# A change to a kernel

A Trainium2 kernel in raw Bass. Each change is traced through the code before it is run; then its result is given, and at the end why.

## The inputs

From the reference program:

~~~python
D_MODEL = 1024
BATCH = 1
SEQ = 256
DEPTH = 1
D_MIX = D_MODEL
HEAD_DIM = 64
D_ATTN = D_MIX // 2
N_Q_HEADS = D_ATTN // HEAD_DIM
N_KV_HEADS = 2
Q_PER_KV = N_Q_HEADS // N_KV_HEADS
WINDOW = 128
BLOCK = WINDOW
D_SSM = D_MIX - D_ATTN
SSM_GROUP = 16
N_SSM_GROUPS = D_SSM // SSM_GROUP
STATE = 64
D_KV = N_KV_HEADS * HEAD_DIM
D_IN = D_ATTN + 2 * D_KV + D_SSM
D_FF = ((8 * D_MODEL // 3 + 127) // 128) * 128
N_MOD = 9
EPS = 1e-6
DEPTH_2 = 2
RMS_EPS = 1e-6
D_FF_2 = 2816
MACARON_WEIGHT = 0.5
N_EVEN = (DEPTH_2 + 1) // 2
N_ODD = DEPTH_2 // 2
POOL_WIDTH = D_MODEL // 2
POOL_GROUPS = 4
POOL_GROUP_DIM = POOL_WIDTH // POOL_GROUPS
POOL_WINDOWS = (2, 4, 8, 16)
HYENA_WIDTH = D_MODEL // 2
HYENA_ORDER = 2
HYENA_SHORT_CONV = 3
HYENA_POS_DIM = 33
HYENA_FILTER_HIDDEN = 64
HYENA_FAST_DECAY_PCT = 0.3
HYENA_SLOW_DECAY_PCT = 1.5
HYENA_DECAY_TARGET = 1e-2
EVEN_IN_WIDTH = POOL_WIDTH + (HYENA_ORDER + 1) * HYENA_WIDTH
EVEN_OUT_WIDTH = POOL_WIDTH + HYENA_WIDTH
def setup_inputs(seed=0):
    out = dict(first_inputs(seed))
    for name, value in second_inputs(seed + 1).items():
        if name != "x":
            out[name + "_2"] = value
    return out
def setup_inputs(seed=0):
    import zlib
    import numpy as np
    out = dict(_drawn_inputs(seed))
    spreads = {}
    factors = {'g_pre_ff1': 3.622,
     'g_post_ff1': 4.798,
     'ssm_a_re': 8.0,
     'ssm_log_step': 2.886,
     'ssm_b_re': 3.159,
     'ssm_b_im': 3.277,
     'ssm_c_re': 3.066,
     'ssm_c_im': 3.217,
     'ssm_b_glu': 8.0,
     'g_attn_out': 2.694,
     'g_ssm_out': 3.086,
     'g_pre_ff2': 3.872,
     'g_post_ff2': 5.959,
     'pool_scale_2': 3.084,
     'mla_q_norm_g_2': 8.0,
     'mla_kv_norm_g_2': 8.0}
    for name, (base, spread) in spreads.items():
        noise = np.random.default_rng([zlib.crc32(name.encode()), seed]).standard_normal(out[name].shape)
        drawn = base * np.exp(spread * noise) if base else spread * noise
        out[name] = __import__('jax').numpy.asarray(drawn.astype(out[name].dtype))
    for name, factor in factors.items():
        out[name] = (out[name] * factor).astype(out[name].dtype)
    return out
~~~

## The kernel

This version passes the check below. Parts that the changes do not touch are left out, as marked.

~~~python
import math
from contextlib import ExitStack
import numpy as np
import concourse.bass as bass
from concourse import mybir
F32 = mybir.dt.float32
F32R = mybir.dt.float32r
I32 = mybir.dt.int32
ALU = mybir.AluOpType
ACT = mybir.ActivationFunctionType
AX = mybir.AxisListType
P = 128
D = 1024
KT = D // P
SEQ = 256
MT = SEQ // P
FF = 2816
FT = FF // P
# ... lines 19 to 21 left out
HEADS, HD = 8, 64
# ... lines 23 to 27 left out
ADA_MIDDLE = (2, 3, 4, 6, 7)
ADA_FIRST = 2 * KT
ADA_GATE_1 = ADA_FIRST + len(ADA_MIDDLE) * KT
ADA_GATE_2 = ADA_GATE_1 + KT
# ... lines 32 to 35 left out
STAGES = [("ffn", 0), ("mix1", 0), ("ffn", 1), ("ffn", 2), ("mix2", 0), ("ffn", 3),
          ("ffn", 4), ("mix3", 0), ("ffn", 5)]
SIZE = {"ffn": FFN_PANELS, "mix1": MIX1_PANELS, "mix2": MIX2_PANELS, "mix3": MIX3_PANELS}
FIRST = {}
# ... lines 40 to 43 left out
COLS = {}
# ... lines 45 to 49 left out
    COLS[_name] = (_w, _n)
    _w += _n
N_COLS = _w
MAGIC = 12582912.0
TWO_PI = 2.0 * math.pi
TWO_PI_HI = 6.28125
TWO_PI_LO = TWO_PI - TWO_PI_HI
LN2_HI = 0.693359375
LN2_LO = math.log(2.0) - LN2_HI
PI_BELOW = 3.1415925
def build_program(nc, panels, ada, cols, rows, sinks, ssm_mats, skip, tables, pool_mats, rope, near,
                  pool_w, decay, mlp_w, feats, x_in, out, spectrum, last_stage):
    ctx = ExitStack()
    with ctx:
# ... lines 64 to 67 left out
        X = sb("X", [P, MT, D])
# ... lines 69 to 75 left out
        C = sb("C", [P, N_COLS])
        ident = sb("ident", [P, P])
        ones = sb("ones", [P, P])
        mods = sb("mods", [P, 6, KT])
        pre_scale = sb("pre_scale", [P, 3, KT])
        stat = sb("stat", [P, 64])
# ... lines 82 to 84 left out
        def region(at, *shape):
            size = int(np.prod(shape))
            assert at + size <= ARENA, (at, shape)
            v = arena[:, at:at + size]
            if len(shape) == 2:
                return v.rearrange("p (a b) -> p a b", b=shape[1])
            if len(shape) == 3:
                return v.rearrange("p (a b c) -> p a b c", b=shape[1], c=shape[2])
            return v
        gated_sum = region(0, MT, D)
# ... lines 95 to 101 stand in the diff
        ada_ring = region(6144, ADA_RING, D)
        gate_row = region(11264, D)
# ... lines 104 to 116 left out
        def col(name, i=0, n=1):
            at, _ = COLS[name]
            return C[:, at + i:at + i + n]
        bank = [ctx.enter_context(nc.psum_tensor(f"bank{i}", [P, 512], F32)) for i in range(8)]
# ... lines 121 to 125 left out
        ada_used = sem("ada_used")
# ... lines 127 to 150 left out
        def act_panels(act, first, n):
            for g in range(first, min(first + n, TOTAL)):
                split_hi(act, g)
        def dve_panels(dve, first, n):
            for g in range(first, min(first + n, TOTAL)):
                split_lo(dve, g)
# ... lines 157 to 207 left out
        diag_done = sem("diag_done")
        turned = sem("turned")
# ... lines 210 to 212 left out
        SS, RS, RSS, RRS = 0, 4, 6, 10
        MINUS_HALF = 60
        diag = sb("diag", [P, MT, P])
# ... lines 216 to 226 left out
        def norm_scalars(n):
            if n in (0, 1, 2):
                return pre_scale[:, n, :], mods[:, 2 * n, :]
            at, _ = COLS["norm_g"]
            return C[:, at + (n - 3) * KT:at + (n - 2) * KT], None
        def mean_square(act, q, source, at):
            return act.activation(squares[:, q, :], source, ACT.Square, scale=D ** -0.5,
                                  accum_out=stat[:, at + q:at + q + 1])
        def quarter(q):
# ... lines 236 to 242 stand in the diff
                    act.wait_ge(x_done, 4 * (n - 1) + i + 1)
                mean_square(act, q, X[:, q // 2, quarter(q)], SS).then_inc(square_done, 1)
        def turned_out(n, k):
            b, half = (4 + k % 4, k // 4) if plain(n) else (4 + k // 2, k % 2)
            return bank[b][:, half * SEQ:(half + 1) * SEQ]
        def of_channel(n, k):
            return KT * n + (k if plain(n) else k | 1) + 1
        def norm_act_rest(act, n):
            sc, sh = norm_scalars(n)
            for k in range(KT):
                act.wait_ge(turned, of_channel(n, k))
                act.activation(h_hi[:, k, :], turned_out(n, k), ACT.Identity, scale=sc[:, k:k + 1],
                               bias=0.0 if sh is None else sh[:, k:k + 1]).then_inc(h_hi_done, 1)
# ... lines 256 to 284 left out
        def diag_dve(dve, n):
            for m in range(MT):
                dve.wait_ge(rstd_done, 2 * n + m + 1)
                dve.tensor_scalar(diag[:, m, :], ident[:, :], stat[:, RS + m:RS + m + 1], None,
                                  ALU.mult).then_inc(diag_done, 1)
        def half_dve(dve, order):
            order(dve.tensor_scalar(stat[:, HALF_RS:HALF_RS + 2], stat[:, RS:RS + 2], 0.5, None, ALU.mult))
        def low_dve(dve, n, order, lo=0, hi=KT):
            sc, sh = norm_scalars(n)
            for k in range(lo, hi):
# ... lines 295 to 297 left out
                if sh is None:
                    ins = dve.scalar_tensor_tensor(out=h_lo[:, k, :], in0=ps, scalar=sc[:, k:k + 1],
                                                   in1=hi_part, op0=ALU.mult, op1=ALU.subtract)
                else:
                    order(dve.tensor_scalar(h32[:, k, :], ps, sc[:, k:k + 1], sh[:, k:k + 1],
                                            ALU.mult, ALU.add))
                    ins = dve.tensor_tensor(h_lo[:, k, :], h32[:, k, :], hi_part, ALU.subtract)
                ins.then_inc(h_lo_done, 1)
        def added(n, half, m):
            return 4 * (n - 1) + by_quarter(n - 1).index(2 * m + half) + 1
        def turn_pe(pe, n, k, m):
# ... lines 309 to 314 stand in the diff
                    pe.wait_ge(x_done, added(n, 0, m))
# ... lines 316 to 325 left out
                for k in range(4, KT):
                    pe.wait_ge(h_lo_done, KT * n + k + 1)
# ... lines 328 to 340 stand in the diff
        silu_done = sem("silu_done")
# ... lines 342 to 356 left out
        def ffn_pe(pe, n):
            base, s0, at = FIRST[("ffn", n)], FT * n, STAGES.index(("ffn", n))
            def up(f, i=0):
                g = base + max(3 * f - 1, 0)
                if s0 + f >= 2:
                    pe.wait_ge(hidden_done, s0 + f - 1 + 2 * i)
                channel_product(pe, gate_out(at, f), g, i)
                channel_product(pe, up_out(at, f), g + 1, i)
# ... lines 365 to 375 left out
            def down(f, i=0, start=False, stop=False):
                pe.wait_ge(f_lo_done, s0 + f + 1 + 2 * i)
                g = base + (3 * FT - 1 if stop else 3 * f + 4)
                token_product(pe, g, f_hi[:, f % 2, :], f_lo[:, f % 2, :], start, stop, i)
            def tiles(lo, hi):
                with pe.Fori(lo, hi) as i:
                    up(2, i)
                    down(1, i)
                    up(3, i)
                    down(2, i)
# ... lines 386 to 388 left out
            if n == 0:
# ... lines 390 to 393 left out
                tiles(5, 6)
# ... lines 395 to 404 stand in the diff
                return
            f = FT - 2
            up(f)
            down(f - 1)
            up(f + 1)
# ... lines 410 to 416 stand in the diff
                    act.wait_ge(gate_scaled, gates_before(n) + f + 1 + 2 * i)
                    act.activation(ffn_buf[:, f % 2, :], gate_buf[:, f % 2, :],
                                   ACT.Silu).then_inc(silu_done, 1)
                else:
                    act.wait_ge(panel_used, base + (3 * f + 1 if f else 2) + RING * i)
                    act.activation(ffn_buf[:, f % 2, :], gate_out(at, f), ACT.Silu).then_inc(silu_done, 1)
                act.wait_ge(hidden_done, s0 + f + 1 + 2 * i)
                act.activation(f_hi[:, f % 2, :], ffn_buf[:, 2 + f % 2, :],
                               ACT.Copy).then_inc(f_hi_done, 1)
            def tiles(lo, hi):
                with act.Fori(lo, hi) as i:
                    for f in (2, 3):
                        for j in range(3):
# ... lines 430 to 439 stand in the diff
                input_wide_act(act)
                tiles(3, 4)
# ... lines 442 to 444 left out
                tiles(5, 6)
                input_map_act(act, 1)
# ... lines 447 to 452 stand in the diff
                act_panels(act, base + 3 * f + 2, 3)
                hidden(f)
            act_panels(act, base + 3 * FT + 2, 1)
        def ffn_dve(dve, n, order):
            base, s0, at = FIRST[("ffn", n)], FT * n, STAGES.index(("ffn", n))
            def hidden(f, i=0, between=None):
                if plain(at):
                    if f == 0:
                        dve.wait_ge(row_done, rows_before(at) + 1)
                    dve.wait_ge(panel_used, base + (3 * f if f else 2) + RING * i)
# ... lines 463 to 469 left out
                dve.wait_ge(panel_used, base + (3 * f + 1 if f else 2) + RING * i)
                dve.tensor_tensor(ffn_buf[:, 2 + f % 2, :], ffn_buf[:, f % 2, :], up_out(at, f),
                                  ALU.mult).then_inc(hidden_done, 1)
                if between:
                    between()
# ... lines 475 to 481 stand in the diff
                            split_lo(dve, base + 3 * f + 2 + j, i)
                        if middle:
# ... lines 484 to 496 stand in the diff
                tiles(0, KT, middle=True)
# ... lines 498 to 503 left out
                for f in (FT - 2, FT - 1):
# ... lines 505 to 508 left out
                    else:
                        for k in (6, 7):
                            ada_add_gate_1(dve, k)
                        hidden(f)
                dve_panels(dve, base + 3 * FT + 2, 1)
# ... lines 514 to 521 stand in the diff
            for f in (FT - 2, FT - 1):
                dve_panels(dve, base + 3 * f + 2, 3)
# ... lines 524 to 584 left out
        c_ready = sem("c_ready")
        x_loaded = sem("x_loaded")
        small_loaded = sem("small_loaded")
        const_ready = sem("const_ready")
        acc_ready = sem("acc_ready")
        late_loaded = sem("late_loaded")
        gain_loaded = sem("gain_loaded")
        column_sums = sem("column_sums")
        mods_done = sem("mods_done")
        gate_sums = sem("gate_sums")
        c_act = stat[:, 16:16 + KT]
        def ada_multiply_add(dve, a, dst, src, c):
            dve.wait_ge(ada_used, a)
            dve.scalar_tensor_tensor(out=dst, in0=src, scalar=c, in1=dst, op0=ALU.mult,
                                     op1=ALU.add).then_inc(ada_used, 1)
        def ada_add(dve, a, dst):
            slot, k = a % ADA_RING, a % KT
            dve.wait_ge(ada_loaded[slot], 16 * (a // ADA_RING + 1))
            if k == 0:
                dve.tensor_scalar(dst, ada_ring[:, slot, :], c_act[:, 0:1], None,
                                  ALU.mult).then_inc(ada_used, 1)
            else:
                ada_multiply_add(dve, a, dst, ada_ring[:, slot, :], c_act[:, k:k + 1])
# ... lines 608 to 612 left out
        def ada_add_middle(dve, c, i):
# ... lines 614 to 616 left out
            c_k = c_act.rearrange("p (k o) -> p k o", o=1)[:, i, :]
# ... lines 618 to 625 stand in the diff
                mm = pe.matmul(bank[to][:, at + k:at + k + 1], part[:, k * P:(k + 1) * P],
                               ones[:, 0:1], start=True, stop=True)
            return mm
# ... lines 629 to 639 stand in the diff
                                     op1=ALU.mult).then_inc(mods_done, 1)
        def gate_pe(pe, r, part, banks, second_wait=None):
            pe.wait_ge(ada_used, (ADA_GATE_1, ADA_GATE_2, ADA_GATE_2 + KT)[r])
            for half, b in enumerate(banks):
                if half and second_wait:
                    pe.wait_ge(*second_wait)
                pe.matmul(bank[b][:, :], ones[:, :], part[:, half * 512:half * 512 + 512],
                          start=True, stop=True).then_inc(gate_sums, 1)
# ... lines 648 to 654 left out
        def ada_middle_pe(pe):
            pe.wait_ge(ada_used, ADA_GATE_1)
# ... lines 657 to 660 left out
        def ada_middle_dve(dve, order):
# ... lines 662 to 667 left out
            dve.scalar_tensor_tensor(out=pre_scale[:, 2, :], in0=mods[:, 5, :], scalar=1.0,
                                     in1=col("g_pre", 16, 8), op0=ALU.add,
                                     op1=ALU.mult).then_inc(mods_done, 1)
# ... lines 671 to 674 left out
        def load_gain(pool, r):
            pool.dma_start(row_of(r), rows[3 + r:4 + r, :].partition_broadcast(P)).then_inc(
                gain_loaded, 16)
        def ada_middle_pool(pool, order):
            pool.wait_ge(h_lo_done, KT)
            order(pool.memset(acc[:, 1:, :], 0.0))
# ... lines 681 to 693 stand in the diff
# ... lines 694 to 702 left out
        def round_off(dve, order, arg, k, turns, hi, lo):
            order(dve.tensor_scalar(k, arg, turns, MAGIC, ALU.mult, ALU.add))
# ... lines 705 to 714 stand in the diff
            order(dve.tensor_scalar(pr(T1), pr(T1), -126.0, 127.0, ALU.max, ALU.min))
            order(dve.tensor_scalar(pr(DT).bitcast(I32), pr(T1), 127.0, 8388608.0, ALU.add, ALU.mult))
            order(dve.scalar_tensor_tensor(out=pr(DT), in0=pr(T2), scalar=1.0, in1=pr(DT),
                                           op0=ALU.add, op1=ALU.mult))
            order(dve.tensor_tensor(pr(XR), pr(DT), col("a_re", 0, 16), ALU.mult))
            order(dve.tensor_tensor(pr(YI), pr(DT), col("a_im", 0, 16), ALU.mult))
            round_off(dve, order, pr(YI), pr(T1), 1.0 / TWO_PI, TWO_PI_HI, TWO_PI_LO)
            dve.tensor_scalar(pr(YI), pr(YI), PI_BELOW, -PI_BELOW, ALU.min,
                              ALU.max).then_inc(angles_ready, 1)
        def params_rest_dve(dve, order):
# ... lines 725 to 750 left out
        def params_act(act):
            act.wait_ge(angles_ready, 1)
            act.activation(pr(SIN), pr(YI), ACT.Sin).then_inc(angles_done, 1)
            act.activation(pr(SINH), pr(YI), ACT.Sin, scale=0.5).then_inc(angles_done, 1)
        def params_rest_act(act):
            act.activation(pr(TANH), pr(XR), ACT.Tanh, scale=0.5).then_inc(angles_done, 1)
# ... lines 757 to 768 left out
        def power_of(table, part, j):
# ... lines 770 to 776 stand in the diff
# ... lines 777 to 859 left out
        def input_map_act(act, part):
            for r in range(4):
                n = 4 * part + r
                act.wait_ge(map_in_psum, n + 2)
                act.activation(input_map[:, part, 4 * r:4 * r + 4, :].rearrange("p s n -> p (s n)"),
                               bank[6 + n % 2][:, :], ACT.Copy).then_inc(map_evacuated, 1)
# ... lines 866 to 868 left out
        spec_loaded = sem("spec_loaded")
        decay_loaded = sem("decay_loaded")
        mlp_product = sem("mlp_product")
        mlp_arg = sem("mlp_arg")
        mlp_sin = sem("mlp_sin")
        taps_product = sem("taps_product")
        decay_done = sem("decay_done")
        taps_done = sem("taps_done")
        tap_squares = sem("tap_squares")
        tap_sums = sem("tap_sums")
        filter_sums = sem("filter_sums")
        squares_added = sem("squares_added")
        filter_scaled = sem("filter_scaled")
        even_odd = sem("even_odd")
# ... lines 883 to 1045 stand in the diff
        y32 = region(4096, 4, SEQ)
# ... lines 1047 to 1499 left out
        m2_loaded = sem("m2_loaded")
# ... lines 1501 to 1518 left out
        def mix2_loads(pool):
            pool.wait_ge(x_done, 12)
            pool.dma_start(forward, pool_mats[4:6].rearrange("i p m t -> p i m t")).then_inc(m2_loaded, 16)
            pool.dma_start(inverse, pool_mats[6:8].rearrange("i p m t -> p i m t")).then_inc(m2_loaded, 16)
# ... lines 1523 to 1528 stand in the diff
# ... lines 1529 to 2016 left out
        def _(sp):
            def load_panel(g0, i=0):
                slot = g0 % RING
                if g0 >= RING:
                    sp.wait_ge(lo_ready, g0 - (RING - 1) + RING * i)
                sp.dma_start(raw[:, slot, :], panels[g0 + RING * i]).then_inc(raw_loaded[slot], 16)
            def load_ada(a, i=0):
                slot = a % ADA_RING
                if a >= ADA_RING:
# ... lines 2026 to 2031 stand in the diff
            for g in range(8):
# ... lines 2033 to 2056 left out
        def _(pool):
            order = Order(pool, pool_order)
            pool.memset(ones[:, :], 1.0).then_inc(const_ready, 1)
# ... lines 2060 to 2066 stand in the diff
                if kind == "mix1":
# ... lines 2068 to 2079 left out
                if at == 7:
                    pool.dma_start(final_row, rows[6:7, :].partition_broadcast(P)).then_inc(final_loaded, 16)
# ... lines 2082 to 2084 left out
            pool.wait_ge(out_stored, 32)
# ... lines 2086 to 2107 stand in the diff
                    mix2_act(act, order)
# ... lines 2109 to 2112 left out
                norm_act(act, at + 1)
# ... lines 2114 to 2132 stand in the diff
                    ffn_dve(dve, n, order)
                elif kind == "mix1":
# ... lines 2135 to 2142 left out
            for m in range(MT):
                dve.wait_ge(rstd_done, 2 * last + m + 1)
                dve.scalar_tensor_tensor(out=final[:, m, :], in0=X[:, m, :],
                                         scalar=stat[:, RS + m:RS + m + 1], in1=final_row[:, :],
                                         op0=ALU.mult, op1=ALU.mult).then_inc(final_done, 1)
# ... lines 2148 to 2155 stand in the diff
                    ffn_pe(pe, n)
# ... lines 2157 to 2171 left out
        order = [g[0], u[0]]
# ... lines 2173 to 2228 left out
    for (name, v), (key, (_, n)) in zip(parts, COLS.items()):
# ... lines 2230 to 2235 left out
    tiles = lambda m: m.reshape(MT, P, SEQ).transpose(1, 0, 2)
    mats = []
    for w in (2, 4, 8, 16):
        lo = np.clip(t - w // 2, 0, SEQ)
        hi = np.clip(t - w // 2 + w, 0, SEQ)
# ... lines 2241 to 2243 left out
    pool_mats = np.stack([tiles(m) for m in mats]).astype(np.float32)
# ... lines 2245 to 2262 left out
    ada = a["w_ada"][0].reshape(KT, P, 9, D).transpose(2, 0, 1, 3)
    ada = np.concatenate([ada[0], ada[1], ada[list(ADA_MIDDLE)].transpose(1, 0, 2, 3).reshape(-1, P, D),
                          ada[5], ada[8]])
# ... lines 2266 to 2272 left out
    mlp_w = np.zeros((64, 2240), np.float32)
# ... lines 2274 to 2294 left out
    spectrum = nc.dram_tensor("spectrum", (2, P, 4, 512), F32, kind="Internal").ap()
# ... lines 2296 to 2298 left out
~~~

## The check

Each version is built for the chip and then run in the instruction-level simulator with its race detector on. The run must end, and the outputs must be finite and agree with the reference within bounds. A version can fail by a data race, a semaphore race, a deadlock, NaN or inf, wrong values, a read of memory that it has not written, or a refusal by the build. The simulator fills memory that was never written with NaN and refuses most reads of bytes that still belong to an earlier tile. The race detector takes semaphore waits and drains, with what follows from them, as order. Queue order serves between TensorE's matmuls and transposes, except in the row-tile case below; on another engine it does not order a compute instruction's write after an earlier compute instruction's read, whatever the distance. It also counts as data races, when nothing orders them, two engines on one PSUM bank and 32-partition quadrant, reads included; two matmuls from different row tiles of one tiling mode into one bank and quadrant; and two Pool instructions in which different Q7 cores both read or both write the same 16 partitions, the cores being counted from each operand's start partition. A wait on an engine's compute instruction covers its earlier compute instructions. Most reads of SBUF or PSUM bytes last written under another tensor's name are refused, padding included.

## Change 1, to the kernel above

~~~diff
--- before.py
+++ after.py
@@ -95,7 +95,7 @@
         h32 = region(2048, KT, SEQ)
         squares = region(2048, 4, 512)
         acc = region(0, len(ADA_MIDDLE), D)
-        acc0 = region(4096, 2, D)
+        acc0 = region(0, 2, D)
         acc_gate_1 = region(5120, D)
         acc_gate_2 = region(4096, D)
         late_panel = region(5120, D)
@@ -236,7 +236,7 @@
             return slice((q % 2) * 512, (q % 2) * 512 + 512)
         def norm_act_squares(act, n, lo=0, hi=4):
             if n == 0:
-                act.wait_ge(x_loaded, 16)
+                act.wait_ge(x_loaded, 32)
             for i in range(lo, hi):
                 q = by_quarter(n - 1)[i]
                 if n:
@@ -309,6 +309,14 @@
             tr = pe.transpose(turned_out(n, k)[:, m * P:(m + 1) * P], X[:, m, k * P:(k + 1) * P], ident[:, :])
             if m == MT - 1:
                 tr.then_inc(turned, 1)
+        def norm_turn_pe(pe, n):
+            for m in range(MT):
+                pe.wait_ge(diag_done, 2 * n + m + 1)
+                for k in range(KT):
+                    mm = pe.matmul(turned_out(n, k)[:, m * P:(m + 1) * P], X[:, m, k * P:(k + 1) * P],
+                                   diag[:, m, :], start=True, stop=True)
+                    if m == MT - 1:
+                        mm.then_inc(turned, 1)
         def norm_pe(pe, n, first):
             if plain(n):
                 for m in range(MT):
@@ -328,13 +336,8 @@
                     first(k)
                 row_pe(pe, n)
                 return
-            for m in range(MT):
-                pe.wait_ge(diag_done, 2 * n + m + 1)
-                for k in range(KT):
-                    mm = pe.matmul(turned_out(n, k)[:, m * P:(m + 1) * P], X[:, m, k * P:(k + 1) * P],
-                                   diag[:, m, :], start=True, stop=True)
-                    if m == MT - 1:
-                        mm.then_inc(turned, 1)
+            if n:
+                norm_turn_pe(pe, n)
             for k in range(KT):
                 pe.wait_ge(h_lo_done, KT * n + k + 1)
                 first(k)
@@ -395,10 +398,15 @@
                 input_map_pe(pe, 1)
                 tiles(6, FT // 2 - 2)
                 ada_middle_pe(pe)
+            elif n == 1:
+                for f in range(2, FT - 2):
+                    up(f)
+                    down(f - 1)
+                    piece_pe(pe, f)
+                pe.wait_ge(filter_sums, 2)
+                gate_pe(pe, 2, acc_gate_2, (6, 7))
             else:
                 tiles(0, FT // 2 - 2)
-            if n == 1:
-                gate_pe(pe, 2, acc_gate_2, (6, 7))
             if at < PLAIN:
                 tiles(FT // 2 - 2, FT // 2 - 1)
                 down(FT - 1, stop=True)
@@ -410,7 +418,7 @@
             pe.wait_ge(f_lo_done, s0 + f + 1)
             last_two_products(pe, base + 3 * f + 4, (f_hi[:, 0, :], f_lo[:, 0, :]),
                               (f_hi[:, 1, :], f_lo[:, 1, :]), (f_lo_done, s0 + f + 2), by_quarter(at))
-        def ffn_act(act, n):
+        def ffn_act(act, n, order):
             base, s0, at = FIRST[("ffn", n)], FT * n, STAGES.index(("ffn", n))
             def hidden(f, i=0):
                 if plain(at):
@@ -430,10 +438,15 @@
                             split_hi(act, base + 3 * f + 2 + j, i)
                         hidden(f, i)
             act_panels(act, base + 3, 2)
+            if n == 1:
+                load_spectrum(act)
             if plain(at):
                 row_act(act, at)
             hidden(0)
             act_panels(act, base + 5, 3)
+            if n == 0:
+                params_act(act)
+                params_rest_act(act)
             hidden(1)
             if n == 0:
                 tiles(0, 3)
@@ -447,6 +460,12 @@
                 tiles(6, 7)
                 output_map_act(act)
                 tiles(7, FT // 2 - 2)
+            elif n == 1:
+                for f in range(2, FT - 2):
+                    act_panels(act, base + 3 * f + 2, 3)
+                    piece_first_act(act, f - 1)
+                    hidden(f)
+                    piece_act(act, order, f - 1)
             else:
                 tiles(0, FT // 2 - 2)
             for f in (FT - 2, FT - 1):
@@ -475,7 +494,7 @@
                 dve.wait_ge(f_hi_done, s0 + f + 1 + 2 * i)
                 dve.tensor_tensor(f_lo[:, f % 2, :], ffn_buf[:, 2 + f % 2, :],
                                   f_hi[:, f % 2, :].bitcast(F32), ALU.subtract).then_inc(f_lo_done, 1)
-            def tiles(lo, hi, middle=False, late=False):
+            def tiles(lo, hi, middle=False):
                 with dve.Fori(lo, hi) as i:
                     for f in (2, 3):
                         for j in range(3):
@@ -484,13 +503,15 @@
                             hidden(f, i, between=lambda: ada_add_middle(dve, (0, 2)[f - 2], i))
                             for c in ((1,), (3, 4))[f - 2]:
                                 ada_add_middle(dve, c, i)
-                        elif late and f == 3:
-                            hidden(f, i, between=lambda: ada_add_late(dve, i))
                         else:
                             hidden(f, i)
             dve_panels(dve, base + 3, 2)
             hidden(0)
+            if n == 0:
+                params_angle_dve(dve, order)
             dve_panels(dve, base + 5, 3)
+            if n == 0:
+                params_rest_dve(dve, order)
             hidden(1)
             if n == 0:
                 dve.wait_ge(acc_ready, 16)
@@ -514,8 +535,13 @@
                 return
             elif n == 1:
                 dve.wait_ge(acc_ready, 48)
-                tiles(0, KT, late=True)
-                tiles(KT, FT // 2 - 2)
+                for f in range(2, FT - 2):
+                    dve_panels(dve, base + 3 * f + 2, 3)
+                    piece_dve(dve, order, f - 1)
+                    if f % 2 and f < 2 * KT + 2:
+                        hidden(f, between=lambda: ada_add_late(dve, f // 2 - 1))
+                    else:
+                        hidden(f)
                 gate_dve(dve, 2, (6, 7), order)
             else:
                 tiles(0, FT // 2 - 2)
@@ -618,8 +644,7 @@
             ada_multiply_add(dve, a + ADA_RING * i, acc[:, c, :], ada_ring[:, slot, :], c_k)
         def ada_add_late(dve, i):
             dve.wait_ge(late_loaded, 16 + 16 * i)
-            c = c_act.rearrange("p (k o) -> p k o", o=1)
-            ada_multiply_add(dve, ADA_GATE_2 + i, acc_gate_2, late_panel, c[:, i, :])
+            ada_multiply_add(dve, ADA_GATE_2 + i, acc_gate_2, late_panel, c_act[:, i:i + 1])
         def sum_columns(pe, part, to, at):
             mm = None
             for k in range(KT):
@@ -629,11 +654,11 @@
         def ada_first_pe(pe):
             for c in range(2):
                 pe.wait_ge(ada_used, 8 * c + 8)
-                sum_columns(pe, acc0[:, c, :], 7, 8 * c).then_inc(column_sums, 1)
+                sum_columns(pe, acc0[:, c, :], 3, 8 * c).then_inc(column_sums, 1)
         def ada_first_dve(dve, order):
             dve.wait_ge(column_sums, 2)
             for j in range(2):
-                order(dve.tensor_tensor(mods[:, j, :], bank[7][:, 8 * j:8 * j + 8],
+                order(dve.tensor_tensor(mods[:, j, :], bank[3][:, 8 * j:8 * j + 8],
                                         col("b_ada", 8 * j, 8), ALU.add))
             dve.scalar_tensor_tensor(out=pre_scale[:, 0, :], in0=mods[:, 1, :], scalar=1.0,
                                      in1=col("g_pre", 0, 8), op0=ALU.add,
@@ -681,13 +706,28 @@
             start_gate(pool, order, acc[:, 0, :], 0)
         def row_of(r):
             return gate_row_1 if r == 1 else gate_row
+        def load_late(pool, i):
+            pool.wait_ge(ada_used, ADA_GATE_2 + i)
+            pool.dma_start(late_panel, ada[ADA_GATE_2 + i]).then_inc(late_loaded, 16)
         def gate_2_pool(pool, order):
             pool.wait_ge(x_done, 8)
             load_gain(pool, 2)
             start_gate(pool, order, acc_gate_2, 2)
-            with pool.Fori(0, KT) as i:
-                pool.wait_ge(ada_used, ADA_GATE_2 + i)
-                pool.dma_start(late_panel, ada[ADA_GATE_2 + i]).then_inc(late_loaded, 16)
+            for i in range(5):
+                load_late(pool, i)
+            even(pool, 0)
+            add_squares(pool, order, 0)
+            load_late(pool, 5)
+            store(pool, 0)
+            load_late(pool, 6)
+            even(pool, 1)
+            load_late(pool, 7)
+            add_squares(pool, order, 1)
+            store(pool, 1)
+            pool.wait_ge(filter_sums, 2)
+            for o in range(2):
+                f = filter_scale[:, 4 * o:4 * o + 4]
+                pool.tensor_tensor(f, f, stat[:, MINUS_HALF:MINUS_HALF + 4], ALU.pow).then_inc(filter_scaled, 1)
         DT, XR, YI, T0, T1, T2, SIN, SINH, TANH, REC, RAD, EM1, COSM1, COS, LR, LI, CR, CI, INV = range(19)
         angles_ready = sem("angles_ready")
         angles_done = sem("angles_done")
@@ -705,10 +745,11 @@
             order(dve.tensor_scalar(k, k, -MAGIC, None, ALU.add))
             order(dve.scalar_tensor_tensor(out=arg, in0=k, scalar=-hi, in1=arg, op0=ALU.mult, op1=ALU.add))
             order(dve.scalar_tensor_tensor(out=arg, in0=k, scalar=-lo, in1=arg, op0=ALU.mult, op1=ALU.add))
-        def params_dve(dve, order):
+        def params_exp_dve(dve, order):
             order(dve.tensor_copy(pr(T0), col("log_step", 0, 16)))
             round_off(dve, order, pr(T0), pr(T1), 1.0 / math.log(2.0), LN2_HI, LN2_LO)
             order(dve.tensor_scalar(pr(T2), pr(T0), 1.0 / 40320, None, ALU.mult))
+        def params_angle_dve(dve, order):
             for n in (7, 6, 5, 4, 3, 2, 1):
                 order(dve.scalar_tensor_tensor(out=pr(T2), in0=pr(T2), scalar=1.0 / math.factorial(n),
                                                in1=pr(T0), op0=ALU.add, op1=ALU.mult))
@@ -770,7 +811,6 @@
             return table[:, part, :, 16 * j:16 * j + 16]
         def tables_pool(pool, order):
             pool.wait_ge(params_done, 1)
-            pool.wait_ge(spectrum_stored, 32)
             pool.dma_start(ssm_raw[:, :, :], ssm_mats).then_inc(ssm_loaded, 16)
             pool.dma_start(skip_rows, skip).then_inc(ssm_loaded, 16)
             load_gain(pool, 0)
@@ -883,163 +923,184 @@
         spec_product = sem("spec_product")
         spec_done = sem("spec_done")
         spectrum_stored = sem("spectrum_stored")
-        dft = region(11264, 2, 2, SEQ)
+        dft = region(12288, 2, 2, SEQ)
         filter_out = region(14336, 2048)
         taps = region(16384, 4, 512)
         decays = region(18432, MT, 1024)
         eo = region(20480, 4, 512)
         spec = region(22528, 4, 512)
         filter_scale = stat[:, 48:56]
-        tap_sq = [region(at, 512) for at in (24576, 25088, 25600, 1024)]
-        decay_rows = region(0, 1024)
+        tap_sq = [region(at, 512) for at in (24576, 6144, 6656, 7168)]
+        decay_rows = region(7680, 1024)
         mlp = region(13312, 1024)
         feat_t, mlp_ws = mlp[0:33, 0:256], mlp[0:64, 256:448]
         mlp_h, mlp_k = mlp[0:64, 448:704], mlp[0:64, 704:960]
+        LAYER_TILES = (2, 4, 6)
+        TAP_TILES = ((8, 9), (13, 14))
+        SUM_TILES = (15, 18)
+        DFT_TILES = ((11, 12), (16, 17))
+        def layer_pe(pe, layer):
+            if layer:
+                pe.wait_ge(mlp_sin, layer)
+                pe.matmul(bank[7][0:64, 0:SEQ], mlp[0:64, 256 + 64 * layer:320 + 64 * layer],
+                          mlp_h, start=True, stop=True).then_inc(mlp_product, 1)
+            else:
+                pe.wait_ge(spec_loaded, 16 * 5)
+                pe.matmul(bank[7][0:64, 0:SEQ], mlp[0:33, 256:320], feat_t,
+                          start=True, stop=True).then_inc(mlp_product, 1)
+        def taps_pe(pe, o, m):
+            pe.wait_ge(mlp_sin, 3)
+            if m:
+                pe.wait_ge(taps_done, 4 * o + 2)
+            elif o:
+                pe.wait_ge(spec_done, 4)
+            for d in range(2):
+                pe.matmul(bank[6 + d][:, :], mlp_h[:, m * P:(m + 1) * P],
+                          filter_out[0:64, o * 1024 + d * 512:o * 1024 + d * 512 + 512],
+                          start=True, stop=True).then_inc(taps_product, 1)
+        def spectrum_rows_pe(pe, o, f):
+            pe.wait_ge(even_odd, 4 * o + 4)
+            if f:
+                pe.wait_ge(spec_done, 4 * o + 2)
+            elif o:
+                pe.wait_ge(filter_sums, 1)
+            else:
+                pe.wait_ge(taps_done, 4)
+            for s in range(2):
+                for m in range(MT):
+                    mm = pe.matmul(bank[6 + s][:, :], dft[:, s, m, f * P:(f + 1) * P],
+                                   eo[:, 2 * m + s, :], start=m == 0, stop=m == MT - 1)
+                mm.then_inc(spec_product, 1)
         def filter_sums_pe(pe, o):
             pe.wait_ge(squares_added, o + 1)
+            if o:
+                pe.wait_ge(spec_done, 8)
+            else:
+                pe.wait_ge(taps_done, 8)
             for c in range(4):
                 mm = pe.matmul(bank[6][:, 4 * o + c:4 * o + c + 1], tap_sq[0][:, c * P:(c + 1) * P],
                                ones[:, 0:1], start=True, stop=True)
             mm.then_inc(tap_sums, 1)
-        TAP_BANKS = ((0, 1, 2, 3), (4, 5, 7, 0))
-        SPEC_BANKS = (1, 2, 3, 0)
-        def spectrum_pe(pe):
-            pe.wait_ge(spec_loaded, 16 * 2)
-            for layer in range(3):
-                if layer:
-                    pe.wait_ge(mlp_sin, layer)
-                    pe.matmul(bank[7][0:64, 0:SEQ], mlp[0:64, 256 + 64 * layer:320 + 64 * layer],
-                              mlp_h, start=True, stop=True).then_inc(mlp_product, 1)
-                else:
-                    pe.matmul(bank[7][0:64, 0:SEQ], mlp[0:33, 256:320], feat_t,
-                              start=True, stop=True).then_inc(mlp_product, 1)
-            pe.wait_ge(mlp_sin, 3)
-            pe.wait_ge(spec_loaded, 16 * 5)
+        def piece_pe(pe, f):
+            if f in LAYER_TILES:
+                layer_pe(pe, LAYER_TILES.index(f))
             for o in range(2):
-                for q in range(4):
-                    m, d = q // 2, q % 2
-                    if (o, q) == (1, 3):
-                        pe.wait_ge(taps_done, 1)
-                    pe.matmul(bank[TAP_BANKS[o][q]][:, :], mlp_h[:, m * P:(m + 1) * P],
-                              filter_out[0:64, o * 1024 + d * 512:o * 1024 + d * 512 + 512],
-                              start=True, stop=True).then_inc(taps_product, 1)
+                if f in TAP_TILES[o]:
+                    taps_pe(pe, o, TAP_TILES[o].index(f))
+                if f in DFT_TILES[o]:
+                    spectrum_rows_pe(pe, o, DFT_TILES[o].index(f))
+                if f == SUM_TILES[o]:
+                    filter_sums_pe(pe, o)
+        def layer_dve(dve, order, layer):
+            dve.wait_ge(mlp_product, layer + 1)
+            order(dve.tensor_scalar(mlp_h, bank[7][0:64, 0:SEQ], col("mlp_b", layer)[0:64, :],
+                                    col("sin_freq", layer)[0:64, :], ALU.add, ALU.mult))
+            round_off(dve, order, mlp_h, mlp_k, 1.0 / TWO_PI, TWO_PI_HI, TWO_PI_LO)
+            dve.tensor_scalar(mlp_h, mlp_h, PI_BELOW, -PI_BELOW, ALU.min, ALU.max).then_inc(mlp_arg, 1)
+        def taps_dve(dve, order, o, m):
+            dve.wait_ge(decay_done, 2 * o + m + 1)
+            if o:
+                dve.wait_ge(even_odd, 4)
+                dve.wait_ge(tap_squares, 4)
+            for d in range(2):
+                q = 2 * m + d
+                dve.wait_ge(taps_product, 4 * o + q + 1)
+                ins = dve.tensor_tensor(taps[:, q, :], bank[6 + d][:, :],
+                                        decays[:, m, d * 512:d * 512 + 512], ALU.mult)
+                if q == 1:
+                    order(ins)
+                    ins = dve.memset(taps[0:1, 1, :], 0.0)
+                ins.then_inc(taps_done, 1)
+        def odd_dve(dve, o):
+            dve.wait_ge(taps_done, 4 * o + 4)
+            if o:
+                dve.wait_ge(spec_product, 4)
+            for m in range(MT):
+                dve.tensor_tensor(eo[:, 2 * m + 1, :], taps[:, 2 * m, :], taps[:, 2 * m + 1, :],
+                                  ALU.subtract).then_inc(even_odd, 1)
+        def filter_sums_dve(dve, o):
+            dve.wait_ge(tap_sums, o + 1)
+            dve.tensor_copy(filter_scale[:, 4 * o:4 * o + 4], bank[6][:, 4 * o:4 * o + 4]).then_inc(filter_sums, 1)
+        def piece_dve(dve, order, f):
+            if f in LAYER_TILES:
+                layer_dve(dve, order, LAYER_TILES.index(f))
             for o in range(2):
-                if o:
-                    filter_sums_pe(pe, 0)
-                pe.wait_ge(even_odd, 4 * o + 4)
-                for q in range(4):
-                    pe.wait_ge(*((spec_done, q + 1) if o else (taps_done, (2, 3, 4, 8)[q])))
-                    f, s = q // 2, q % 2
-                    for m in range(MT):
-                        mm = pe.matmul(bank[SPEC_BANKS[q]][:, :], dft[:, s, m, f * P:(f + 1) * P],
-                                       eo[:, 2 * m + s, :], start=m == 0, stop=m == MT - 1)
-                    mm.then_inc(spec_product, 1)
-            filter_sums_pe(pe, 1)
-        def spectrum_dve(dve, order, spare):
-            for layer in range(3):
-                dve.wait_ge(mlp_product, layer + 1)
-                order(dve.tensor_scalar(mlp_h, bank[7][0:64, 0:SEQ], col("mlp_b", layer)[0:64, :],
-                                        col("sin_freq", layer)[0:64, :], ALU.add, ALU.mult))
-                round_off(dve, order, mlp_h, mlp_k, 1.0 / TWO_PI, TWO_PI_HI, TWO_PI_LO)
-                dve.tensor_scalar(mlp_h, mlp_h, PI_BELOW, -PI_BELOW, ALU.min,
-                                  ALU.max).then_inc(mlp_arg, 1)
-                if layer == 0:
-                    params_dve(dve, order)
-                    dve.wait_ge(c_ready, 1)
-                else:
-                    spare()
-            params_rest_dve(dve, order)
-            for _ in range(3):
-                spare()
+                if f in TAP_TILES[o]:
+                    taps_dve(dve, order, o, TAP_TILES[o].index(f))
+                if f == TAP_TILES[o][1] + 1:
+                    odd_dve(dve, o)
+                if f == SUM_TILES[o]:
+                    filter_sums_dve(dve, o)
+        def load_spectrum(act):
+            act.dma_start(feat_t, feats).then_inc(spec_loaded, 16)
+            act.dma_start(mlp_ws, mlp_w[:, 0:192]).then_inc(spec_loaded, 16)
+            act.dma_start(filter_out[0:64, :], mlp_w[:, 192:2240]).then_inc(spec_loaded, 16)
+            act.dma_start(dft[:, 0, :, :], pool_mats[4]).then_inc(spec_loaded, 16)
+            act.dma_start(dft[:, 1, :, :], pool_mats[5]).then_inc(spec_loaded, 16)
+            load_decay(act, 0)
+        def load_decay(act, o):
+            act.dma_start(decay_rows, decay[o:o + 1, :].partition_broadcast(P)).then_inc(decay_loaded, 16)
+        def decay_factors_act(act, o):
+            if o:
+                act.wait_ge(taps_done, 4)
+            for m in range(MT):
+                at = COLS["neg_t"][0] + m
+                act.activation(decays[:, m, :], decay_rows, ACT.Exp, scale=C[:, at:at + 1]).then_inc(decay_done, 1)
+            if o == 0:
+                act.wait_ge(decay_done, 2)
+                load_decay(act, 1)
+        def magnitudes_act(act, order, o):
+            act.wait_ge(decay_loaded, 16 * (o + 1))
+            order(act.activation(decay_rows, decay_rows, ACT.Abs))
+        def tap_squares_act(act, o, m):
+            if o:
+                act.wait_ge(tap_sums, 1)
+            for q in (2 * m, 2 * m + 1):
+                act.wait_ge(taps_done, 4 * o + q + 1)
+                act.activation(tap_sq[q], taps[:, q, :], ACT.Square).then_inc(tap_squares, 1)
+        def spectrum_rows_act(act, o, f):
+            if o:
+                act.wait_ge(spectrum_stored, 16)
+            for s in range(2):
+                q = 2 * f + s
+                act.wait_ge(spec_product, 4 * o + q + 1)
+                act.activation(spec[:, q, :], bank[6 + s][:, :], ACT.Copy).then_inc(spec_done, 1)
+        def piece_first_act(act, f):
             for o in range(2):
-                for q in range(4):
-                    m, d = q // 2, q % 2
-                    dve.wait_ge(taps_product, 4 * o + q + 1)
-                    dve.wait_ge(decay_done, 2 * o + m + 1)
-                    if o:
-                        dve.wait_ge(even_odd, 4)
-                        dve.wait_ge(tap_squares, 4)
-                    ins = dve.tensor_tensor(taps[:, q, :], bank[TAP_BANKS[o][q]][:, :],
-                                            decays[:, m, d * 512:d * 512 + 512], ALU.mult)
-                    if q == 1:
-                        order(ins)
-                        ins = dve.memset(taps[0:1, 1, :], 0.0)
-                    ins.then_inc(taps_done, 1)
-                    if q == 1:
-                        spare()
-                for _ in range(3 * o):
-                    spare()
-                dve.wait_ge(taps_done, 4 * o + 4)
-                if o:
-                    dve.wait_ge(spec_product, 4)
-                for m in range(MT):
-                    dve.tensor_tensor(eo[:, 2 * m + 1, :], taps[:, 2 * m, :], taps[:, 2 * m + 1, :],
-                                      ALU.subtract).then_inc(even_odd, 1)
-                for _ in range(3):
-                    spare()
-        def filter_sums_dve(dve):
-            dve.wait_ge(tap_sums, 2)
-            dve.tensor_copy(filter_scale, bank[6][:, 0:8]).then_inc(filter_sums, 1)
-        def spectrum_act(act, order):
-            for layer in range(3):
+                if f in DFT_TILES[o]:
+                    spectrum_rows_act(act, o, DFT_TILES[o].index(f))
+        def piece_act(act, order, f):
+            if f in LAYER_TILES:
+                layer = LAYER_TILES.index(f)
                 act.wait_ge(mlp_arg, layer + 1)
                 then(act, act.activation(mlp_h, mlp_h, ACT.Sin), mlp_sin, layer + 1)
-                if layer == 0:
-                    params_act(act)
-            params_rest_act(act)
-            def decay_factors(o):
-                act.wait_ge(decay_loaded, 16 * (o + 1))
-                order(act.activation(decay_rows, decay_rows, ACT.Abs))
-                if o:
-                    act.wait_ge(taps_done, 4)
-                for m in range(MT):
-                    at = COLS["neg_t"][0] + m
-                    act.activation(decays[:, m, :], decay_rows, ACT.Exp,
-                                   scale=C[:, at:at + 1]).then_inc(decay_done, 1)
-            decay_factors(0)
-            act.wait_ge(decay_done, 2)
-            act.dma_start(decay_rows, decay[1:2, :].partition_broadcast(P)).then_inc(decay_loaded, 16)
-            for o in range(2):
-                if o:
-                    act.wait_ge(tap_sums, 1)
-                for q in range(4):
-                    act.wait_ge(taps_done, 4 * o + q + 1)
-                    act.activation(tap_sq[q], taps[:, q, :], ACT.Square).then_inc(tap_squares, 1)
-                if o == 0:
-                    decay_factors(1)
-            for o in range(2):
-                if o:
-                    act_panels(act, 0, 3)
-                    act.wait_ge(spectrum_stored, 16)
-                for q in range(4):
-                    act.wait_ge(spec_product, 4 * o + q + 1)
-                    act.activation(spec[:, q, :], bank[SPEC_BANKS[q]][:, :], ACT.Copy).then_inc(spec_done, 1)
-        def spectrum_pool(pool, order):
-            def even(o):
-                pool.wait_ge(taps_done, 4 * o + 4)
-                if o:
-                    pool.wait_ge(spec_product, 4)
-                for m in range(MT):
-                    pool.tensor_tensor(eo[:, 2 * m, :], taps[:, 2 * m, :], taps[:, 2 * m + 1, :],
-                                       ALU.add).then_inc(even_odd, 1)
-            def add_squares(o):
-                pool.wait_ge(tap_squares, 4 * o + 4)
-                order(pool.tensor_tensor(tap_sq[0], tap_sq[0], tap_sq[1], ALU.add))
-                order(pool.tensor_tensor(tap_sq[2], tap_sq[2], tap_sq[3], ALU.add))
-                pool.tensor_tensor(tap_sq[0], tap_sq[0], tap_sq[2], ALU.add).then_inc(squares_added, 1)
-            def store(o):
-                pool.wait_ge(spec_done, 4 * o + 4)
-                pool.dma_start(spectrum[o], spec[:, :, :]).then_inc(spectrum_stored, 16)
-            even(0)
-            add_squares(0)
-            even(1)
-            store(0)
-            add_squares(1)
-            store(1)
-            pool.wait_ge(filter_sums, 1)
-            for o in range(2):
-                f = filter_scale[:, 4 * o:4 * o + 4]
-                pool.tensor_tensor(f, f, stat[:, MINUS_HALF:MINUS_HALF + 4], ALU.pow).then_inc(filter_scaled, 1)
+            if f == 5:
+                magnitudes_act(act, order, 0)
+            if f == 7:
+                decay_factors_act(act, 0)
+            if f in (9, 10):
+                tap_squares_act(act, 0, f - 9)
+            if f == 10:
+                magnitudes_act(act, order, 1)
+            if f == 11:
+                decay_factors_act(act, 1)
+            if f in (15, 16):
+                tap_squares_act(act, 1, f - 15)
+        def even(pool, o):
+            pool.wait_ge(taps_done, 4 * o + 4)
+            if o:
+                pool.wait_ge(spec_product, 4)
+            for m in range(MT):
+                pool.tensor_tensor(eo[:, 2 * m, :], taps[:, 2 * m, :], taps[:, 2 * m + 1, :],
+                                   ALU.add).then_inc(even_odd, 1)
+        def add_squares(pool, order, o):
+            pool.wait_ge(tap_squares, 4 * o + 4)
+            order(pool.tensor_tensor(tap_sq[0], tap_sq[0], tap_sq[1], ALU.add))
+            order(pool.tensor_tensor(tap_sq[2], tap_sq[2], tap_sq[3], ALU.add))
+            pool.tensor_tensor(tap_sq[0], tap_sq[0], tap_sq[2], ALU.add).then_inc(squares_added, 1)
+        def store(pool, o):
+            pool.wait_ge(spec_done, 4 * o + 4)
+            pool.dma_start(spectrum[o], spec[:, :, :]).then_inc(spectrum_stored, 16)
         u_t = region(4096, 4, SEQ)
         q_t = region(1024, 4, SEQ)
         u_steps = region(5120, STATE_TILES, BLOCKS)
@@ -1523,6 +1584,7 @@
             pool.dma_start(averages.rearrange("p (i m) t -> p i m t", m=MT),
                            pool_mats[0:4].rearrange("i p m t -> p i m t")).then_inc(m2_loaded, 16)
             pool.dma_start(pool_ws, pool_w).then_inc(m2_loaded, 16)
+            pool.wait_ge(spectrum_stored, 32)
             pool.dma_start(filters.rearrange("p (o q) c -> p o q c", o=2),
                            spectrum.rearrange("o p q c -> p o q c")).then_inc(m2_loaded, 16)
         def forward_pe(pe, first_bank, o):
@@ -2026,6 +2088,7 @@
                     sp.wait_ge(ada_used, a - (ADA_RING - 1) + ADA_RING * i)
                 sp.dma_start(ada_ring[:, slot, :], ada[a + ADA_RING * i]).then_inc(ada_loaded[slot], 16)
             sp.dma_start(C[:, :], cols).then_inc(small_loaded, 16)
+            sp.dma_start(ident[:, :], tables[0]).then_inc(x_loaded, 16)
             sp.dma_start(X[:, :, :], x_in.rearrange("(m p) d -> p m d", p=P)).then_inc(x_loaded, 16)
             for a in range(ADA_FIRST):
                 load_ada(a)
@@ -2060,7 +2123,6 @@
             pool.memset(stat[:, MINUS_HALF:MINUS_HALF + 4], -0.5).then_inc(const_ready, 1)
             pool.wait_ge(const_ready, 2)
             norm_pool(pool, 0, order)
-            spectrum_pool(pool, order)
             ada_middle_pool(pool, order)
             tables_pool(pool, order)
             for at, (kind, n) in enumerate(stages):
@@ -2086,22 +2148,15 @@
         @block.scalar
         def _(act):
             order = Order(act, act_order)
-            act.dma_start(ident[:, :], tables[0]).then_inc(small_loaded, 16)
-            act.dma_start(feat_t, feats).then_inc(spec_loaded, 16)
-            act.dma_start(mlp_ws, mlp_w[:, 0:192]).then_inc(spec_loaded, 16)
-            act.wait_ge(small_loaded, 32)
+            act.wait_ge(small_loaded, 16)
             act.activation(c_act, col("c", 0, 8), ACT.Silu).then_inc(c_ready, 1)
-            act.wait_ge(spec_loaded, 32)
-            act.dma_start(filter_out[0:64, :], mlp_w[:, 192:2240]).then_inc(spec_loaded, 16)
-            act.dma_start(dft[:, 0, :, :], pool_mats[4]).then_inc(spec_loaded, 16)
-            act.dma_start(dft[:, 1, :, :], pool_mats[5]).then_inc(spec_loaded, 16)
-            act.dma_start(decay_rows, decay[0:1, :].partition_broadcast(P)).then_inc(decay_loaded, 16)
             norm_act_squares(act, 0)
-            spectrum_act(act, order)
+            act_panels(act, 0, 3)
+            act.wait_ge(mods_done, 1)
             norm_act_rest(act, 0)
             for at, (kind, n) in enumerate(stages):
                 if kind == "ffn":
-                    ffn_act(act, n)
+                    ffn_act(act, n, order)
                 elif kind == "mix1":
                     mix1_act(act, order)
                 elif kind == "mix2":
@@ -2114,19 +2169,15 @@
         @block.vector
         def _(dve):
             order = Order(dve, dve_order)
-            ada_next = iter(range(ADA_FIRST))
-            def spare():
-                a = next(ada_next, None)
-                if a is not None:
-                    ada_add(dve, a, acc0[:, a // KT, :])
-            dve.wait_ge(small_loaded, 32)
-            spectrum_dve(dve, order, spare)
-            for _ in range(ADA_FIRST):
-                spare()
+            dve.wait_ge(small_loaded, 16)
+            params_exp_dve(dve, order)
+            dve.wait_ge(c_ready, 1)
+            for a in range(ADA_FIRST):
+                ada_add(dve, a, acc0[:, a // KT, :])
+                if a == 4:
+                    diag_dve(dve, 0)
             dve_panels(dve, 0, 3)
-            filter_sums_dve(dve)
             ada_first_dve(dve, order)
-            diag_dve(dve, 0)
             low_dve(dve, 0, order)
             for at, (kind, n) in enumerate(stages):
                 if kind == "ffn":
@@ -2148,8 +2199,7 @@
         @block.tensor
         def _(pe):
             pe.wait_ge(const_ready, 2)
-            pe.wait_ge(small_loaded, 32)
-            spectrum_pe(pe)
+            norm_turn_pe(pe, 0)
             ada_first_pe(pe)
             for at, (kind, n) in enumerate(stages):
                 if kind == "ffn":
~~~

### Trace

**Step 1. The diff by hunk.**
- `acc0` moves from words 4096 to 0..2048. The n = 0 squares wait for `x_loaded` 32.
- `norm_turn_pe` is split out of `norm_pe`. Norm 0 calls it in the prologue, on banks 4–7.
- ffn 1's `tiles` Fori becomes a Python loop f = 2..19 on PE, ACT and DVE, with spectrum pieces between.
- In ffn 0, `params_act`, `params_rest_act`, `params_angle_dve` and `params_rest_dve` sit around `hidden(0)` and `hidden(1)`.
- The first column sums move from bank 7 to bank 3.
- `gate_2_pool` is unrolled, with `even`, `add_squares` and `store` between loads.
- `tables_pool` loses its `spectrum_stored` wait, and `mix2_loads` gains one.
- `dft`, `tap_sq` and `decay_rows` move. The spectrum uses banks 6 and 7 only, and `filter_sums` counts to 2.
- `ident` loads from SP on `x_loaded`, and `small_loaded` ends at 16.

**Step 2. Prologue loads.** `x_loaded` gets 16 from `ident` and 16 from X. Could 32 be met early? The Trainium skill says that only a full count shows landing when DMAs share a semaphore; 32 is the full count of both. PE and DVE have no direct wait for X or `ident`. The chain is ACT squares, Pool's reciprocal root, `rstd_done`, `diag_dve`, then `diag_done` before `norm_turn_pe`. That covers both tensors. The printed `small_loaded` waits are all 16 now, met by `cols` alone.

**Step 3. Prologue progress.** DVE adds a = 0..4, then `diag_dve(dve, 0)` waits for `rstd_done` 1 and 2. Those need ACT's squares and Pool, neither of which waits for DVE here. SP blocks at a = 5 on `ada_used` 1, already given at a = 0. PE finishes `norm_turn_pe`, then waits for `ada_used` 8 and 16. ACT's three panels come after all ada loads, which DVE keeps consuming. No cycle forms.

**Step 4. Modulation.** Formerly `diag_dve` followed `ada_first_dve`, so `turned` implied finished mods. That implication is gone. ACT now has `act.wait_ge(mods_done, 1)`, incremented by the `pre_scale` write after the ordered `mods` writes. DVE's own read of `pre_scale` in `low_dve` sits beside left-out lines 295–297; its `hi_part` comes from ACT, which runs after that wait. Bank 3 is read by DVE after `column_sums` 2, and PE's next products wait for `h_lo_done`, later on DVE. Banks 4–7 no longer receive sums while norm 0 occupies them.

**Step 5. `acc0` at 0..2048.** Squares and `h32` use 2048..4096, so they are disjoint from it. Pool's memset of `acc[:, 1:, :]` and the load of `acc[:, 0, :]` follow `h_lo_done` 8, after the column sums read `acc0`. Ordered.

**Step 6. ffn 0 parameters.** DVE runs `hidden(0)`, angles, panels 5..7, rest, `hidden(1)`. ACT runs `hidden(0)`, panels 5..7, `params_act`. ACT waits for `angles_ready`, which precedes DVE's panels; DVE's panels need ACT's splits, issued before that wait. Pool's work for `acc_ready` 16 precedes its `params_done` wait. XR's write is ordered before the YI clamp that signals. T0, T1 and T2 stay live from the prologue; `pr`'s address is left out.

**Step 7. Loop bounds.** FT = 22. PE does `up(2..19)` and `down(1..18)`, then `tiles(9, 10)` gives `up(20)`, `down(19)`, `up(21)`, `down(20)`. ACT and DVE continue with f = 20 and 21. No tile is skipped or repeated.

**Step 8. Early pieces.** Piece t runs on PE after `up(t)`, and on DVE and ACT in loop t + 1. Layers at t = 2, 4, 6: PE waits for `spec_loaded` 80, all five DMAs, and then alternates with `mlp_arg` and `mlp_sin`. Each rewrite of bank 7 or `mlp_h` follows the previous consumer. Taps at t = 8 wait for `mlp_sin` 3; at t = 9 PE waits for `taps_done` 2, given by DVE in loop 9 before `hidden(9)`. DVE needs `decay_done` 1, from ACT's piece 7 in loop 8.

**Step 9. Middle pieces.** `even_odd` reaches 4 from DVE (t = 10) and Pool together; the waits use the full 4, and round two starts only after `spec_product` 4, so the two rounds cannot mix. At t = 11 and 12 PE writes banks 6 and 7 after `taps_done` 4, then `spec_done` 2. At t = 13 it waits for `spec_done` 4, from ACT's `piece_first_act(12)` placed before `hidden(13)`. Could ACT behind `hidden(13)` stall PE? That early placement prevents it. `decays` is rewritten after `taps_done` 4.

**Step 10. Last pieces.** t = 15: sums in bank 6 after `taps_done` 8. t = 16: `filter_sums` 1 and `even_odd` 8. t = 17: `spec_done` 6. t = 18: `squares_added` 2 and `spec_done` 8. `gate_pe` uses banks 6 and 7 after `filter_sums` 2, given by DVE in loop 19. ACT's second squares wait for `tap_sums` 1, after PE read `tap_sq[0]`. `spec` is rewritten after `spectrum_stored` 16, which store 0 alone can supply.

**Step 11. Pool against the late adds.** Adds i = 0..7 fall at f = 3, 5, ..., 17. Loads 0..4 need four adds, done at f = 9, before `even(0)` is required at PE's t = 11. Load 5 follows `add_squares(0)`, whose squares ACT makes in loops 10 and 11; add 5 is at f = 13. Load 6 follows `store(0)` (`spec_done` 4, ACT loop 13); add 6 is at f = 15. Load 7 follows `even(1)`, whose taps end in DVE loop 15 before `hidden(15)`; add 7 is at f = 17. `add_squares(1)` needs ACT loop 17, and PE needs it at t = 18. No wait points forward.

**Step 12. Arena.** `acc_gate_2` 4096..5120, `late_panel` to 6144, three `tap_sq` to 7680, `decay_rows` to 8704, `gate_row` 11264..12288, `dft` to 13312, `mlp` to 14336, `filter_out` to 16384, `taps`, `decays`, `eo` and `spec` to 24576, `tap_sq[0]` to 25088. All are disjoint, and the top is below the old 26112. ACT issues `load_spectrum` after norm 2, which depends on the finished mix1 residual. mix1's remaining buffers are left out.

**Step 13. Spectrum into mix2.** The DRAM read follows `pool.wait_ge(spectrum_stored, 32)`, the full total. The four earlier mix2 loads wait only for `x_done` 12, while store 1 may still read `spec`; their addresses are left out, so no overlap can be claimed. `filter_scaled` follows `filter_sums` 2 on Pool, in SBUF.

**Step 14. Weighing.** No printed line gives a cycle, an open bank conflict or an unwritten read. The riskiest new access is the rewriting of banks 6 and 7 by taps, spectrum rows, sums and gate in turn; `spec_done`, `taps_done` and `filter_sums` close each turn. The remaining doubt is unseen overlap with mix1 or mix2 buffers, which would show as a data race. The forecast is a pass.

Verdict before the run: it passes the check (chance of passing: 73 in 100).

### Result

The version passed the check. It also gave the right result on a Trainium2 chip.

## Why change 1 passed

A near version failed with a data race:

~~~text
RaceCondition: Single-core race (core 0)
READ(spectrum) without proper synchronization with prior op WRITE(spectrum) that updates spectrum_stored to 32, but this READ only waited on spectrum_stored >= 16. Both are SDMA packets (numbered per (queue, engine) ring, over the whole run, in the order their producers registered them): prior is packets on SWDGE queue 0 (qPoolDynamic) engines 0,1,2,3,4,5,6,7,8,9,10,11,12,13,14,15 (#19 on engine 0); current is packets on SWDGE queue 0 (qPoolDynamic) engines 0,1,2,3,4,5,6,7,8,9,10,11,12,13,14,15 (#24 on engine 0): same ring (engine 0), but no packet from #19 up to (not including) #24 carries DM [cut]
[cut]
~~~

From that version to this one:

~~~diff
--- before.py
+++ after.py
@@ -1585,4 +1585,5 @@
                            pool_mats[0:4].rearrange("i p m t -> p i m t")).then_inc(m2_loaded, 16)
             pool.dma_start(pool_ws, pool_w).then_inc(m2_loaded, 16)
+            pool.wait_ge(spectrum_stored, 32)
             pool.dma_start(filters.rearrange("p (o q) c -> p o q c", o=2),
                            spectrum.rearrange("o p q c -> p o q c")).then_inc(m2_loaded, 16)
~~~

The most fragile point is the trip through DRAM. `store` writes `spectrum[o]` from Pool, and `mix2_loads` later reads all of `spectrum` into `filters`.

Before the change, `tables_pool` held `pool.wait_ge(spectrum_stored, 32)` on the same queue, before mix1. The change removes it, because the stores now happen during ffn 1. It adds the same wait directly before the `filters` load.

Two stores of 16 each make 32, so that wait covers both. ACT's `act.wait_ge(spectrum_stored, 16)` covers only `store(0)`. `pool.wait_ge(filter_sums, 2)` follows `store(1)` but depends on PE and DVE, not on that DMA.

The near version differs by this one wait. Its message names a READ of `spectrum` that "only waited on spectrum_stored >= 16" against the WRITE that brings it to 32. The 16 is what ACT waited for, and `spec_done` carries it to Pool. The prior write is therefore `store(1)`.

The message also places both on the same ring without counting that as order. The deciding rule is in the Trainium skill's DMA page: a DMA's read is not ordered after an earlier DMA's write, even through one engine, so a DMA reading what another wrote must wait for its completion semaphore.

The trace in hindsight. The forecast was right. Step 13 decided the point the near run exposes: the `spectrum` read follows a wait for the full 32. Step 14 instead ranked the reuse of banks 6 and 7 as the riskiest access; the waits it names are there, but the near run shows the DRAM read as the place that broke.

Steps 4, 6, 12 and 13 left doubts on unprinted lines: the wait before `low_dve` reads, the address behind `pr`, mix1's remaining buffers, and the mix2 targets against `spec` while `store(1)` may still read it. The simulator's pass found no race in any of these, and the chip gave the right result.

To carry over. When DMA stores move later in a kernel, find the wait that ordered their DRAM reader and check that a wait for the full count of every store still stands before that read, since the same queue does not order them.
